# Re-paced precomputation of the w_down pair sums in DRAM (separate copy and accumulate schedules tied to the weight-load count), with a longer look-ahead in the last column pass

A Trainium2 kernel in Tile, reviewed for correctness before it was run.

## The reference

~~~python
import jax, jax.numpy as jnp
from jax import lax
import numpy as np
D_MODEL = 2048
BATCH = 1
SEQ = 256
DEPTH = 1
HEAD_DIM = 64
N_HEADS_SWA = 16
N_KV_SWA = 2
N_HEADS_FOX = 16
WINDOW = 128
BLOCK = 128
D_FF = 5632
CONV_WIDTH = 3
EPS = 1e-6
D_SWA = N_HEADS_SWA * HEAD_DIM
D_KV_SWA = N_KV_SWA * HEAD_DIM
D_FOX = N_HEADS_FOX * HEAD_DIM
D_MIX = D_SWA + D_FOX
D_IN = D_SWA + 2 * D_KV_SWA + 3 * D_FOX + N_HEADS_FOX
kernel_name = "hymba_swa_sink_fox_alibi_convffn"
def rmsnorm(x, g):
    xf = x.astype(jnp.float32)
    y = xf * lax.rsqrt(jnp.mean(xf * xf, axis=-1, keepdims=True) + EPS)
    return (y * g.astype(jnp.float32)).astype(x.dtype)
def alibi_slopes(n):
    return jnp.asarray(2.0 ** (-8.0 * np.arange(1, n + 1) / n), dtype=jnp.float32)
def swa_sink_attention(q, k, v, sinks):
    B, S, H, D = q.shape
    KV = k.shape[2]
    G = H // KV
    nB = S // BLOCK
    scale = 1.0 / np.sqrt(D)
    qb = q.reshape(B, nB, BLOCK, KV, G, D)
    def band(t):
        tp = jnp.pad(t, ((0, 0), (BLOCK, 0), (0, 0), (0, 0)))[:, :S]
        return jnp.concatenate([tp.reshape(B, nB, BLOCK, KV, D), t.reshape(B, nB, BLOCK, KV, D)], axis=2)
    kb, vb = band(k), band(v)
    s = jnp.einsum('bnqkgd,bnskd->bnkgqs', qb, kb).astype(jnp.float32) * scale
    q_loc = BLOCK + jnp.arange(BLOCK)
    k_loc = jnp.arange(2 * BLOCK)
    dist = (q_loc[:, None] - k_loc[None, :]).astype(jnp.float32)
    blk_start = jnp.arange(nB) * BLOCK - BLOCK
    k_abs = blk_start[:, None] + k_loc[None, :]
    mask = (dist >= 0)[None] & (dist < WINDOW)[None] & (k_abs >= 0)[:, None, :]
    slopes = alibi_slopes(H).reshape(KV, G)
    s = s - slopes[:, :, None, None] * dist
    s = jnp.where(mask[None, :, None, None], s, -jnp.inf)
    sink = sinks.astype(jnp.float32).reshape(KV, G)[None, None, :, :, None, None]
    m = jnp.maximum(jnp.max(s, axis=-1, keepdims=True), sink)
    p = jnp.exp(s - m)
    p = p / (jnp.sum(p, axis=-1, keepdims=True) + jnp.exp(sink - m))
    o = jnp.einsum('bnkgqs,bnskd->bnqkgd', p.astype(v.dtype), vb)
    return o.reshape(B, S, H, D)
def forgetting_attention(q, k, v, log_f):
    B, S, H, D = q.shape
    nB = S // BLOCK
    scale = 1.0 / np.sqrt(D)
    c = lax.cumsum(log_f, axis=1)
    cT = jnp.transpose(c, (0, 2, 1))
    qb = jnp.moveaxis(q.reshape(B, nB, BLOCK, H, D), 1, 0)
    cb = jnp.moveaxis(cT.reshape(B, H, nB, BLOCK), 2, 0)
    k_pos = jnp.arange(S)
    def one_block(args):
        q_blk, c_blk, n = args
        s = jnp.einsum('bqhd,bshd->bhqs', q_blk, k).astype(jnp.float32) * scale
        s = s + c_blk[..., None] - cT[:, :, None, :]
        q_pos = n * BLOCK + jnp.arange(BLOCK)
        s = jnp.where((q_pos[:, None] >= k_pos[None, :])[None, None], s, -jnp.inf)
        p = jax.nn.softmax(s, axis=-1)
        return jnp.einsum('bhqs,bshd->bqhd', p.astype(v.dtype), v)
    o = lax.map(one_block, (qb, cb, jnp.arange(nB)))
    return jnp.moveaxis(o, 0, 1).reshape(B, S, H, D)
def causal_dwconv(u, w, b):
    S = u.shape[1]
    up = jnp.pad(u, ((0, 0), (CONV_WIDTH - 1, 0), (0, 0)))
    y = b
    for kk in range(CONV_WIDTH):
        y = y + up[:, kk:kk + S] * w[kk]
    return y
def setup_inputs(seed: int = 0) -> dict:
    key = jax.random.key(seed)
    ks = jax.random.split(key, 17)
    f32 = jnp.float32
    nrm = lambda k, shape, s: jax.random.normal(k, shape, f32) * s
    gain = lambda k, n: 1.0 + 0.05 * jax.random.normal(k, (DEPTH, n), f32)
    return {
        "x": jax.random.normal(ks[0], (BATCH, SEQ, D_MODEL), f32),
        "pre_mix_g": gain(ks[1], D_MODEL),
        "w_in": nrm(ks[2], (DEPTH, D_MODEL, D_IN), D_MODEL ** -0.5),
        "b_forget": 2.0 + 0.5 * jax.random.normal(ks[3], (DEPTH, N_HEADS_FOX), f32),
        "sinks": nrm(ks[4], (DEPTH, N_HEADS_SWA), 1.0),
        "grp_swa_g": gain(ks[5], D_SWA),
        "grp_fox_g": gain(ks[6], D_FOX),
        "w_out": nrm(ks[7], (DEPTH, D_MIX, D_MODEL), D_MIX ** -0.5),
        "post_mix_g": gain(ks[8], D_MODEL),
        "pre_ffn_g": gain(ks[9], D_MODEL),
        "w_up": nrm(ks[10], (DEPTH, D_MODEL, 2 * D_FF), D_MODEL ** -0.5),
        "conv_w": nrm(ks[11], (DEPTH, CONV_WIDTH, 2 * D_FF), CONV_WIDTH ** -0.5),
        "conv_b": nrm(ks[12], (DEPTH, 2 * D_FF), 0.02),
        "w_down": nrm(ks[13], (DEPTH, D_FF, D_MODEL), D_FF ** -0.5),
        "post_ffn_g": gain(ks[14], D_MODEL),
    }
def reference(x, pre_mix_g, w_in, b_forget, sinks, grp_swa_g, grp_fox_g, w_out, post_mix_g,
              pre_ffn_g, w_up, conv_w, conv_b, w_down, post_ffn_g):
    B, S, _ = x.shape
    cuts = np.cumsum([D_SWA, D_KV_SWA, D_KV_SWA, D_FOX, D_FOX, D_FOX])
    for l in range(DEPTH):
        h = rmsnorm(x, pre_mix_g[l])
        proj = h @ w_in[l]
        q_a, k_a, v_a, q_b, k_b, v_b, f_b = jnp.split(proj, cuts, axis=-1)
        o_a = swa_sink_attention(q_a.reshape(B, S, N_HEADS_SWA, HEAD_DIM),
                                 k_a.reshape(B, S, N_KV_SWA, HEAD_DIM),
                                 v_a.reshape(B, S, N_KV_SWA, HEAD_DIM), sinks[l])
        log_f = jax.nn.log_sigmoid(f_b.astype(jnp.float32) + b_forget[l].astype(jnp.float32))
        o_b = forgetting_attention(q_b.reshape(B, S, N_HEADS_FOX, HEAD_DIM),
                                   k_b.reshape(B, S, N_HEADS_FOX, HEAD_DIM),
                                   v_b.reshape(B, S, N_HEADS_FOX, HEAD_DIM), log_f)
        o_a = rmsnorm(o_a.reshape(B, S, D_SWA), grp_swa_g[l])
        o_b = rmsnorm(o_b.reshape(B, S, D_FOX), grp_fox_g[l])
        mix = jnp.concatenate([o_a, o_b], axis=-1) @ w_out[l]
        x = x + rmsnorm(mix, post_mix_g[l])
        h = rmsnorm(x, pre_ffn_g[l])
        u = causal_dwconv(h @ w_up[l], conv_w[l], conv_b[l])
        gate, val = jnp.split(u, 2, axis=-1)
        y = (jax.nn.gelu(gate, approximate=True) * val) @ w_down[l]
        x = x + rmsnorm(y, post_ffn_g[l])
    return x
_drawn_inputs = setup_inputs
def setup_inputs(seed=0):
    import zlib
    import numpy as np
    out = dict(_drawn_inputs(seed))
    spreads = {}
    factors = {'conv_b': 3.541}
    for name, (base, spread) in spreads.items():
        noise = np.random.default_rng([zlib.crc32(name.encode()), seed]).standard_normal(out[name].shape)
        drawn = base * np.exp(spread * noise) if base else spread * noise
        out[name] = __import__('jax').numpy.asarray(drawn.astype(out[name].dtype))
    for name, factor in factors.items():
        out[name] = (out[name] * factor).astype(out[name].dtype)
    return out
~~~

## The kernel before

This version passed the check below.

Parts that the change does not touch are left out, as marked.

~~~python
from contextlib import ExitStack
import concourse.bass as bass
import concourse.tile as tile
from concourse import mybir
from concourse._compat import with_exitstack
from concourse.masks import make_identity
F32 = mybir.dt.float32
F32R = mybir.dt.float32r
BF16 = mybir.dt.bfloat16
AF = mybir.ActivationFunctionType
ALU = mybir.AluOpType
AX = mybir.AxisListType
PSUM = bass.MemoryType.PSUM
DRAM = bass.MemoryType.DRAM
P = 128
S = 256
D = 2048
DFF = 5632
H = 16
KT = D // P
EPS = 1e-6
NEG = -1e30
FHALF = 22
HOLD = 3
SKIP = 12
FAST = (0, 2, 4, 5, 6, 7)
@with_exitstack
def hybrid_layer(ctx: ExitStack, tc: tile.TileContext, x, pre_mix_g, w_in, b_forget, sinks,
                 grp_swa_g, grp_fox_g, w_out, post_mix_g, pre_ffn_g, w_up, conv_w, conv_b,
                 w_down, post_ffn_g, out):
    nc = tc.nc
    pe, act, dve, pool, sp = nc.tensor, nc.scalar, nc.vector, nc.gpsimd, nc.sync
    xf, of = x[0], out[0]
    w_in, w_out, w_up, w_down = w_in[0], w_out[0], w_up[0], w_down[0]
    conv_w = conv_w[0]
    const = ctx.enter_context(tc.tile_pool(name="const", bufs=1))
    main = ctx.enter_context(tc.tile_pool(name="main", bufs=1))
    wp = ctx.enter_context(tc.tile_pool(name="wp", bufs=4))
    small = ctx.enter_context(tc.tile_pool(name="small", bufs=4))
    ps = ctx.enter_context(tc.tile_pool(name="ps", bufs=1, space=PSUM))
    ctx.enter_context(tc.manual_schedule(engines={mybir.EngineType.PE}))
    def bank(tag="acc"):
        return ps.tile([P, 512], F32, tag=tag, bufs=4, name="bank_" + tag)
    now, todo = [0], {}
    def tick():
        now[0] += 1
        for f in todo.pop(now[0], []):
            f()
    def later(n, f):
        todo.setdefault(now[0] + n, []).append(f)
    UNIT = 1024
    WB = 5
    pair_sums, sum_steps, loads, paused = {}, [], [0], [False]
    def make_sums(half, u):
        k = half * FHALF + 2 * u
        chunks = slice(0, 2) if half else slice(0, 1)
        t13, t24 = (tc.dram_tile([P, D], F32, name=n) for n in ("t13", "t24"))
        pair_sums[half, u] = t13, t24
        (t1, t3), (t2, t4), (b11, b12), (b21, b22) = (
            [w.rearrange("p (s x c) -> p s x c", s=2, x=2)[:, :, x, :] for x in range(2)]
            for w in (t13, t24, *(w_down[(k + a) * P:(k + a + 1) * P, :] for a in range(2))))
        def put(to, src, ch=slice(0, 2)):
            return lambda: sp.dma_start(to[:, ch, :], src[:, ch, :])
        def add(to, src, ch=slice(0, 2)):
            return lambda: pool.dma_start(to[:, ch, :], src[:, ch, :], accum_op=ALU.add)
        return [put(t1, b11), put(t3, b22), add(t1, b12), add(t3, b12), put(t2, b22, chunks),
                put(t4, b21, chunks), add(t2, t1, chunks), add(t4, t2, chunks)]
    def w_load(src, a, c, pin=False):
        raw = wp.tile([P, UNIT], F32, tag="raw", bufs=5, name="raw")
        i = sp.dma_start(raw[:, :a * c].rearrange("p (a c) -> p a c", a=a), src)
        if pin:
            tc.keep_in_program_order(i)
        loads[0] += 1
        if loads[0] > SKIP and loads[0] * 5 % 13 < 5 and sum_steps and not paused[0]:
            tc.keep_in_program_order(sum_steps.pop(0)())
        return raw, a, c
    last = []
    for half in range(2):
        for u in FAST:
            steps = make_sums(half, u)
            sum_steps += steps[:2] + last + steps[2:7]
            last = steps[7:]
    sum_steps += last
    LOW = 56
    def w_parts(n, keep=None, still=False):
        if keep and keep[0] is None:
            return keep[1]
        if keep:
            return [keep[0].tile([P, UNIT], F32R, tag="h" + x, bufs=keep[1], name="w" + x)[:, :n]
                    for x in ("hi", "lo")]
        hi = wp.tile([P, UNIT], F32R, tag="whi", bufs=WB, name="whi")
        lo = wp.tile([P, UNIT + 128], F32R, tag="wlo", bufs=WB, name="wlo")
        c = LOW if still else 0
        return [hi[:, :n], lo[:, c:c + n]]
    def w_high(unit, keep=None, still=False):
        raw, a, c = unit
        n = a * c
        hi, lo = w_parts(n, keep, still)
        act.copy(hi, raw[:, :n])
        def low():
            dve.tensor_tensor(lo, raw[:, :n], hi.bitcast(F32), op=ALU.subtract)
        return [x.rearrange("p (a c) -> p a c", a=a) for x in (hi, lo)], low
    def w_split(unit, pin=False, keep=None, begun=None, between=None, still=False):
        raw, a, c = unit
        n = a * c
        hi, lo = begun or w_parts(n, keep, still)
        for i in range(2 if between else 1):
            cs = slice(i * 512, i * 512 + 512) if between else slice(0, n)
            if i:
                between()
            if not between or i:
                i1 = act.copy(hi[:, cs], raw[:, cs])
                if pin:
                    tc.keep_in_program_order(i1)
            i2 = dve.tensor_tensor(lo[:, cs], raw[:, cs], hi[:, cs].bitcast(F32), op=ALU.subtract)
            if pin:
                tc.keep_in_program_order(i2)
        return [x.rearrange("p (a c) -> p a c", a=a) for x in (hi, lo)]
    def w_unit(src, a, c, keep=None):
        return w_split(w_load(src, a, c), keep=keep)
    def w_rows(w, k0, a, c0, c):
        return w[k0 * P:(k0 + a) * P, c0:c0 + c].rearrange("(a p) c -> p a c", p=P)
    ident = const.tile([P, P], F32, tag="ident", name="ident")
    make_identity(nc, ident)
    ones = const.tile([P, P], F32, tag="ones", name="ones")
    pool.memset(ones, 1.0)
    mhalf = const.tile([P, 1], F32, tag="mhalf", name="mhalf")
    pool.memset(mhalf, -0.5)
    const.tile([P, 120], F32, tag="room", name="room_c")
    small.tile([P, 112], F32, tag="room", bufs=1, name="room_s")
    gpre = const.tile([16, P], F32, tag="gpre", name="gpre")
    act.dma_start(gpre, pre_mix_g.rearrange("o (a p) -> (o a) p", p=P))
    x_in = main.tile([P, 2, D], F32, tag="x", name="x_in")
    xv = xf.rearrange("(t p) c -> p t c", p=P)
    first = [[], []]
    head = wp.tile([P, UNIT], F32, tag="raw", bufs=5, name="raw")
    for i in range(2):
        cs = slice(i * 256, (i + 1) * 256)
        tc.keep_in_program_order(sp.dma_start(x_in[:, :, cs], xv[:, :, cs]))
        tc.keep_in_program_order(
            sp.dma_start(head[:, i * 512:(i + 1) * 512].rearrange("p (a c) -> p a c", a=2),
                         w_rows(w_in, i * 2, 2, 1024, 256)))
    first[0].append((head, 4, 256))
    first[1].append(w_load(w_rows(w_in, 0, 4, 0, 256), 4, 256, True))
    def first_load(c):
        cs = slice(c * 512, (c + 1) * 512)
        tc.keep_in_program_order(sp.dma_start(x_in[:, :, cs], xv[:, :, cs]))
        for i, c0 in enumerate((1024, 0)):
            first[i].append(w_load(w_rows(w_in, c * 4, 4, c0, 256), 4, 256, True))
    first_load(1)
    junk = const.tile([P, 512], BF16, tag="junk", bufs=1, name="junk")
# ... lines 152 to 157 left out
    gcol = const.tile([P, 48], F32, tag="gcol", name="gcol")
# ... lines 159 to 161 left out
    def rstd_of(ssq, n, out_tag):
        v = small.tile([P, 1], F32, tag="rv", name="rv")
        dve.tensor_scalar(v, ssq, 1.0 / n, EPS, op0=ALU.mult, op1=ALU.add)
        r = small.tile([P, 1], F32, tag=out_tag, bufs=2, name=out_tag)
        pool.tensor_tensor(r, v, mhalf, op=ALU.pow)
        return r
    hT = main.tile([P, KT, 512], F32R, tag="hT", name="hT")
    def to_T(srcs, t0, n, g0, pin=False):
        for part in range(2):
            for kt, tb in srcs:
# ... lines 172 to 178 left out
                if pin:
                    tc.keep_in_program_order(i)
    def diag_of(r):
        dg = small.tile([P, P], F32, tag="diag", bufs=2, name="diag")
        dve.tensor_scalar(dg, ident, r, None, op0=ALU.mult)
        return dg
    def row_of(dgs, bk):
        for t, dg in enumerate(dgs):
            pe.matmul(bk[:, t * P:(t + 1) * P], ones, dg, start=True, stop=True)
        return bk[:, 0:256]
    def unit_T(parts, u, banks, ticks=True, halves=False):
        hi, lo = parts
        def high(a):
# ... lines 192 to 195 left out
        def low(a):
            for m, b in enumerate(banks):
                pe.matmul(b[:, 256:512], lo[:, a, m * P:(m + 1) * P],
                          hT[:, u * 4 + a, 0:256], start=False, stop=False)
        high(0)
        high(1)
# ... lines 202 to 212 left out
    def proj_T(w, c0, banks):
        for v in (0, 2):
            parts = [w_split(w_load(w_rows(w, u * 4, 4, c0, 256), 4, 256), still=True)
                     for u in (v, v + 1)]
            steps = [(u, a) for u in range(2) for a in range(4)]
            def high(u, a):
                kt = (v + u) * 4 + a
# ... lines 220 to 222 left out
            def low(u, a):
                for m, b in enumerate(banks):
                    pe.matmul(b[:, 256:512], parts[u][1][:, a, m * P:(m + 1) * P],
                              hT[:, (v + u) * 4 + a, 0:256], start=False, stop=False)
            for n, (u, a) in enumerate(steps[:-1]):
                high(u, a)
                if n in (2, 5):
                    tick()
            for n, (u, a) in enumerate(steps):
                low(u, a)
                if n == 4:
                    tick()
            high(*steps[-1])
            tick()
    def proj_T4(w, c0, banks):
        parts = {}
        def get(*us):
            for u in us:
                parts[u] = w_split(w_load(w_rows(w, u * 4, 4, c0, 256), 4, 256), still=True)
# ... lines 242 to 246 left out
        def low(kt):
            u, a = divmod(kt, 4)
            for m, b in enumerate(banks):
                pe.matmul(b[:, 256:512], parts[u][1][:, a, m * P:(m + 1) * P],
                          hT[:, kt, 0:256], start=False, stop=False)
        get(0, 1)
        for kt in range(8):
            high(kt)
        for kt in range(8):
            low(kt)
        tick()
        get(2, 3)
        for kt in range(8, 16):
            low(kt)
        for kt in range(8, 16):
            high(kt)
    def mm3(b, lhs, t, hi, lo, cols, first, last):
        h, l = lhs[:, t * P:(t + 1) * P], lhs[:, 256 + t * P:256 + (t + 1) * P]
        for i, (a, r) in enumerate(((h, hi), (h, lo), (l, hi))):
            pe.matmul(b, a, r[:, cols], start=(first and i == 0), stop=(last and i == 2))
    def split(hi, lo, src):
        act.copy(hi, src)
        dve.tensor_tensor(lo, src, hi.bitcast(F32), op=ALU.subtract)
    with tc.tile_pool(name="mixp", bufs=1) as mp:
        oT = [mp.tile([P, 512], F32R, tag="oT", bufs=16, name=f"oT{j}") for j in range(16)]
        sqs = mp.tile([P, 2, S], F32, tag="sqs", name="sqs")
        att = tc.tile_pool(name="att", bufs=1)
        ap = att.__enter__()
        rpre, dpre = [], []
        sqx = [small.tile([P, 4], F32, tag=f"sqx{t}", bufs=1, name=f"sqx{t}") for t in range(2)]
# ... lines 277 to 289 left out
        def x_square(n):
            for _ in range(n):
                c, t = squares.pop(0)
                tc.keep_in_program_order(
                    act.activation(junk, x_in[:, t, c * 512:(c + 1) * 512], AF.Square,
                                   accum_out=sqx[t][:, c:c + 1]))
        scr = main.tile([P, 2 * D], F32, tag="y", name="scr")
# ... lines 297 to 306 left out
        begun = w_parts(UNIT, still=True)
        tc.keep_in_program_order(dve.tensor_copy(begun[0][:, 0:512], head[:, 0:512]))
        x_part(0, (0,), "acc")
        bkv = [bank("att"), bank("att")]
        bq0 = [bank(), bank()]
        for u in range(4):
            if u:
                parts = w_split(first[0][u], True, still=True)
            else:
                parts = w_split(first[0][u], True, begun=begun,
                                between=lambda: x_part(0, (1,), "acc"))
            if u < 2:
                first_load(u + 2)
            unit_T(parts, u, bkv, False, u == 0)
            if u:
                x_square((2, 3, 2)[u - 1])
# ... lines 323 to 327 left out
            else:
                for t in range(2):
                    st = small.tile([P, 1], F32, tag="st", name="st")
# ... lines 331 to 335 left out
        gst = const.tile([32, P], F32, tag="gst", name="gst")
        sp.dma_start(gst[0:16, :], pre_ffn_g.rearrange("o (a p) -> (o a) p", p=P))
        sp.dma_start(gst[16:24, :], grp_swa_g.rearrange("o (a p) -> (o a) p", p=P))
        sp.dma_start(gst[24:32, :], grp_fox_g.rearrange("o (a p) -> (o a) p", p=P))
        bfb = const.tile([P, H], F32, tag="bfb", name="bfb")
        sp.dma_start(bfb, b_forget[0].partition_broadcast(P))
        snk = const.tile([P, H], F32, tag="snk", name="snk")
        sp.dma_start(snk, sinks[0].partition_broadcast(P))
        nsnk = const.tile([P, H], F32, tag="nsnk", name="nsnk")
        pool.tensor_scalar(nsnk, snk, -1.0, None, op0=ALU.mult)
        def gains():
            gb2 = bank("att")
            pe.transpose(gb2[:, :32], gst, ident[:32, :32])
            dve.tensor_copy(gcol[:, 16:48], gb2[:, :32])
        later(5, gains)
        pool.iota(dist, pattern=[[-1, 256]], base=P, channel_multiplier=1,
                  allow_small_or_imprecise_dtypes=True)
        pool.affine_select(out=dist, in_=dist, compare_op=ALU.is_ge, fill=-NEG, base=P,
                           pattern=[[-1, 256]], channel_multiplier=1)
        pool.affine_select(out=dist, in_=dist, compare_op=ALU.is_ge, fill=-NEG, base=-1,
                           pattern=[[1, 256]], channel_multiplier=-1)
        for u, base in ((u0, 0), (u1, -P)):
            pool.memset(u, 1.0)
            pool.affine_select(out=u, in_=u, compare_op=ALU.is_ge, fill=0.0, base=base,
                               pattern=[[1, 256]], channel_multiplier=-1)
        vpa = ap.tile([P, 2, 2, P], F32R, tag="vpa", name="vpa")
        vpb = main.tile([P, 2, 2, 8, P], F32R, tag="x", name="vpb")
        NK = 3
        keys = ap.tile([P, 2 * NK, S], F32R, tag="keys", name="keys")
# ... lines 365 to 367 left out
        def evac_sum(b, dst, row):
            c = scratch()
            act.copy(c, b[:, 256:512])
            dve.tensor_tensor(dst, b[:, 0:256], c, op=ALU.add)
            pool.tensor_tensor(dst, dst, row, op=ALU.mult)
        def q_pair(b):
            q = scratch()
            evac_sum(b, q, rowq)
            qh = ap.tile([P, 256], F32R, tag="qh", bufs=6, name="qh")
            ql = ap.tile([P, 256], F32R, tag="ql", bufs=6, name="ql")
# ... lines 378 to 384 left out
        def attend(j, q, ki, values, table, h0, sink, at, shared=False):
# ... lines 386 to 388 left out
            def scores():
# ... lines 390 to 397 left out
                nm = small.tile([P, 2, 2], F32, tag="nm", name="nm")
# ... lines 399 to 404 left out
                rs = small.tile([P, 2, 2], F32, tag="rs", name="rs")
                if sink:
                    es = small.tile([P, 2, 2], F32, tag="es", name="es")
# ... lines 408 to 421 left out
            def transposes():
                p = st["p"]
                st["h"] = ap.tile([P, 2, 384], F32R, tag="ph", name="ph")
                st["l"] = ap.tile([P, 2, 384], F32R, tag="pl", name="pl")
# ... lines 426 to 430 left out
            def weighted():
# ... lines 432 to 435 left out
                if shared:
# ... lines 437 to 441 left out
                    low = ap.tile([64, 2, 256], F32, tag="olow", name="olow")
# ... lines 443 to 454 left out
            def pv():
                sq = ap.tile([P, 256], F32, tag="sqo", bufs=1, name="sqo")
# ... lines 457 to 468 left out
            def tables():
                st["p"] = ap.tile([P, 2, 384], F32, tag="p", bufs=2, name="p")
# ... lines 471 to 482 left out
        cq = ap.tile([P, 2, H], F32, tag="cq", name="cq")
        def fox_pair(p, q, ki, at):
            def table(t):
                cb = ap.tile([P, 2, 256], F32, tag="cb", bufs=2, name="cb")
# ... lines 487 to 528 left out
        z = ap.tile([P, 2, H], F32, tag="z", name="z")
# ... lines 530 to 552 left out
        az = ap.tile([P, 2, H], F32, tag="az", name="az")
# ... lines 554 to 556 left out
        lf = ap.tile([P, 2, H], F32, tag="lf", name="lf")
        dve.scalar_tensor_tensor(lf, z, 0.0, az, op0=ALU.min, op1=ALU.subtract)
        def cumsum():
# ... lines 560 to 567 left out
            pe.matmul(cb1[:, H:2 * H], u0[:, P:256], lf[:, 0, :], start=True, stop=False)
            pe.matmul(cb1[:, H:2 * H], u1[:, P:256], lf[:, 1, :], start=False, stop=True)
            dve.tensor_copy(cq, cb1[:, 0:2 * H].rearrange("p (t h) -> p t h", t=2))
        later(7, cumsum)
# ... lines 572 to 578 left out
        rstd_a, rstd_b = [], []
        later(30, lambda: group_rstd(0, rstd_a))
        for g in range(4):
            bq = [bank(), bank()]
# ... lines 583 to 586 left out
            for m in range(2):
                ki = (2 * g + m + 2) % NK
                k_pair(bk[m], ki)
                fox_pair(2 * g + m, qs[m], ki, stages(6, m))
        later(stages(6, 1)[2] + 4, lambda: group_rstd(1, rstd_b))
        mix_sb = main.tile([P, 2, D], F32, tag="y", name="mix_sb")
        mix = [[mix_sb[:, t, n * 512:(n + 1) * 512] for n in range(4)] for t in range(2)]
        def out_half(half, evac, chunks):
            for n in chunks:
                b2 = [bank(), bank()]
                for u in range(4):
# ... lines 598 to 610 left out
        hold = tc.tile_pool(name="hold", bufs=1)
        hp = hold.__enter__()
        gbc = hp.tile([P, D], F32, tag="gbc", name="gbc_mix")
        sp.dma_start(gbc, post_mix_g[0].partition_broadcast(P))
        x_sb = main.tile([P, 2, D], F32, tag="x", name="x_sb")
        for t in range(2):
            sp.dma_start(x_sb[:, t, :], xf[t * P:(t + 1) * P, :])
        msq = [small.tile([P, 5], F32, tag=f"msq{t}", bufs=1, name=f"msq{t}") for t in range(2)]
        def evac_b(t, n, b, h=None):
# ... lines 620 to 623 left out
            act.activation(junk[:, cs], m, AF.Square, accum_out=msq[t][:, i:i + 1])
            pool.tensor_tensor(m, m, gbc[:, n * 512:(n + 1) * 512][:, cs], op=ALU.mult)
        out_half(1, evac_b, range(2))
        hT2 = main.tile([P, KT, 512], F32R, tag="hT", name="hT2")
# ... lines 628 to 630 left out
        sq2 = [small.tile([P, 4], F32, tag=f"sqm{t}", bufs=1, name=f"sqm{t}") for t in range(2)]
        def mix_rstd(t):
            st = small.tile([P, 1], F32, tag="st", name="st_m")
# ... lines 634 to 659 left out
        def out_cols(n, t, cs):
# ... lines 661 to 663 left out
            return b
        order = tc.manual_schedule(engines={mybir.EngineType.Activation, mybir.EngineType.DVE,
                                            mybir.EngineType.Pool})
        order.__enter__()
        whole = slice(0, 512)
        kept = {2: [], 3: []}
        pieces = []
        for n in (2, 3):
            for u in range(4):
# ... lines 673 to 675 left out
                kept[n] += [(u * 2 + a, hi[:, a, :], lo[:, a, :]) for a in range(2)]
                if n == 3 and u == 3:
                    evac_b(0, 2, pieces[0])
            if n == 2:
                pieces.append(out_cols(2, 0, whole))
        gate = []
        def gate_unit(u):
            (hi, lo), low = w_high(w_load(w_rows(w_up, u * 4, 4, 0, 256), 4, 256),
                                       still=True)
            gate.extend((hi[:, i, :], lo[:, i, :]) for i in range(4))
            return low
        gate_unit(0)()
# ... lines 688 to 709 left out
        for n in range(4):
            residual(1, n)
        hold.__exit__(None, None, None)
    with tc.tile_pool(name="ffn", bufs=1) as fp:
        cst = fp.tile([88, 4, P], F32, tag="cst", name="cst")
# ... lines 715 to 717 left out
        cw = fp.tile([P, 4, 88], F32, tag="cw", name="cw")
        rowf = fp.tile([P, 256], F32, tag="rowf", name="rowf")
        def ffn_tables():
            for t in range(2):
                st2 = small.tile([P, 1], F32, tag="st", name="st_x")
# ... lines 723 to 731 left out
        NU = 4
        ubuf, rings, cnt = [], {}, [0]
        ROOM = 2080
        def conv_room():
            room = fp.tile([P, ROOM], F32, tag="room", name="room")
            ubuf[:] = [room[:, i * 258:(i + 1) * 258] for i in range(NU)]
            for u in ubuf:
                pool.memset(u[:, 0:2], 0.0)
            at = NU * 258
            rings["cs"] = [room[:, at + i * 256:at + (i + 1) * 256] for i in range(3)]
            room = fp.tile([P, 2 * UNIT], F32, tag="gates", name="room")
# ... lines 743 to 745 left out
        def from_ring(tag):
            r = rings[tag]
            r.append(r.pop(0))
            return r[-1]
        conv_room()
        y_sb = main.tile([P, 2, D], F32, tag="y", name="y_sb")
        def conv(b, ch, dst_tag):
            return conv_end(*conv_begin([(b, ch, dst_tag)])[0])
        def conv_begin(blocks):
            us, cs = [], []
# ... lines 756 to 760 left out
            for (b, _, _), u, c in zip(blocks, us, cs):
                dve.tensor_tensor(u[:, 2:258], b[:, 0:256], c, op=ALU.add)
                pool.tensor_tensor(u[:, 2:258], u[:, 2:258], rowf, op=ALU.mult)
            begun = []
            for (_, ch, tag), u in zip(blocks, us):
                y = from_ring(tag)
                act.activation(y, u[:, 2:258], AF.Identity, bias=cw[:, 3, ch:ch + 1],
                               scale=cw[:, 2, ch:ch + 1])
                begun.append((u, y, ch))
            return begun
        def conv_end(u, y, ch):
            dve.scalar_tensor_tensor(y, u[:, 1:257], cw[:, 1, ch:ch + 1], y, op0=ALU.mult,
                                     op1=ALU.add)
            dve.scalar_tensor_tensor(y, u[:, 0:256], cw[:, 0, ch:ch + 1], y, op0=ALU.mult,
                                     op1=ALU.add)
            return y
        def first_gate():
            banks = [bank(), bank()]
            def one(t, u):
# ... lines 780 to 782 left out
                def v(x):
                    return x.rearrange("p (h t c) -> p h t c", h=2, t=2)[:, :, t, :]
                for low in (False, True)[:1 if both and t == 0 else 2]:
                    for kt in range(u * 4, u * 4 + 4):
                        hi, lo = gate[kt]
                        for m, b in enumerate(banks):
                            ms = slice(m * P, (m + 1) * P)
                            if low:
                                pe.matmul(b[:, 256 + ls.start:256 + ls.stop], lo[:, ms],
                                          hT[:, kt, ls], start=False,
                                          stop=(t == 1 and kt == KT - 1))
                            else:
                                pe.matmul(v(b), hi[:, ms], v(hT[:, kt, :]),
                                          start=(t == 0 and kt == 0), stop=False)
            one(0, 0)
            one(0, 1)
# ... lines 799 to 813 left out
        def token_sums(g, to, y0, y1):
            s = fp.tile([P, 3, P], F32, tag="cst", name="s")
# ... lines 816 to 822 left out
            split(g[0][:, 0:256], g[0][:, 256:512], y0)
            split(to[:, :384], to[:, 384:], s.rearrange("p k c -> p (k c)"))
        def product(b, lh, ll, rhs, cols, first, last, to=None):
            hi, lo = rhs
            for i, (a, r) in enumerate(((lh, hi), (lh, lo), (ll, hi))):
                pe.matmul(b[:, to] if to else b, a, r[:, cols], start=(first and i == 0),
                          stop=(last and i == 2))
        def column_pass(G, sums, weights, some, order, k00, c0, load, parts, hold=1):
            left, right = slice(0, 512), slice(512, UNIT)
            ready_sums = k00 or c0 == 0
            fast = [u for u in order if u in some]
            plain = [u for u in order[:-hold] if u not in some]
            ready, started, held, banks = {}, set(), [], []
            def of(k, t):
                return G[k][:, t * P:(t + 1) * P], G[k][:, 256 + t * P:256 + (t + 1) * P]
            def first(bk):
                new = id(bk) not in started
                started.add(id(bk))
                return new
            def prepare(u):
                k = k00 + 2 * u
                if u not in some:
                    return [parts(load(w_rows(w_down, k + a, 1, c0, UNIT)), UNIT)
                            for a in range(2)]
                b11 = parts(load(w_rows(w_down, k, 1, c0, 512)), 512)
                w13, w24 = (w[:, c0:c0 + UNIT].rearrange("p (a c) -> p a c", a=1)
                            for w in weights[u])
                r13 = load(w13)
                r2 = load(w_rows(w_down, k + 1, 1, c0, UNIT))
                f13 = parts(r13, UNIT)
                if ready_sums:
                    r24 = load(w24)
                else:
                    r24 = r13
                    dve.tensor_tensor(r24[:, left], r2[:, right], r13[:, left], op=ALU.add)
                    dve.tensor_tensor(r24[:, right], r2[:, left], r24[:, left], op=ALU.add)
                b2 = parts(r2, UNIT)
                return b11, f13, b2, parts(r24, UNIT)
            def ahead(*us):
                for u in us:
                    ready[u] = prepare(u)
            def seven(u, forms, m1, m5, m7, m6, p2, p3, p4):
                k, end = 2 * u, u == fast[-1]
                b11, f13, b2, f24 = forms
                def s_of(j):
                    return of(k, 1) if j == 3 else [sums[u][:, i * 384 + j * P:i * 384 + (j + 1) * P]
                                                    for i in range(2)]
                steps = [(m1, of(k, 0), b11, left), (m5, s_of(3), f13, left),
                         (m7, s_of(0), f13, right), (p2, of(k + 1, 0), b2, left),
                         (p3, s_of(2), b2, right), (m6, s_of(1), f24, left),
                         (p4, of(k + 1, 1), f24, right)]
                if u == fast[0]:
                    steps = steps[0:3] + steps[5:] + steps[3:5]
                for bk, a, b, cols in steps:
                    product(bk, *a, b, cols, first(bk), end and bk in (m1, m5, m7, m6))
            def run(add_early):
                early, late = ([bank(tag) for _ in range(4)] for tag in ("acc", "att"))
                banks.extend(zip(late, (0, 0, 1, 1), (left, right, left, right)))
                for i, u in enumerate(order):
                    forms = ready.pop(u) if u in ready else prepare(u)
                    if u in some:
                        seven(u, forms, *early, *late[:3])
                        if u == fast[-1]:
                            ahead(*order[i + 1:i + 3])
                            add_early(*early)
                    elif i >= len(order) - hold:
                        held.extend((2 * u + a, forms[a]) for a in range(2))
                    else:
                        for a in range(2):
                            for bk, t, cols in banks:
                                product(bk, *of(2 * u + a, t), forms[a], cols, first(bk),
                                        hold > 1 and bk is late[3] and a == 1 and
                                        u == plain[-1])
                return late
            def block(i, bk=None, cols=None):
                b, t, c = banks[i]
                for n, (k, w) in enumerate(held):
                    product(bk or b, *of(k, t), w, cols or c, bk is not None and n == 0,
                            n == len(held) - 1, cols and slice(cols.start - 512, cols.stop - 512))
            return ahead, run, block
        raw_turns, split_turns, cycles = [], [], [None, None]
        def load(src):
            if not raw_turns:
                raw_turns.extend(cycles[0])
            raw, c = raw_turns.pop(0), src.shape[-1]
            if raw is None:
                return w_load(src, 1, c)[0]
            sp.dma_start(raw[:, :c].rearrange("p (a c) -> p a c", a=1), src)
            return raw
        def parts(src, n):
            if not split_turns:
                split_turns.extend(cycles[1])
            to = split_turns.pop(0)
            hi, lo = w_parts(n) if to is None else [x[:, :n] for x in to]
            split(hi, lo, src[:, :n])
            return hi, lo
        def column_passes():
            paused[0] = True
            extra = fp.tile([P, UNIT], F32, tag="extra", name="extra")
            raw_turns[:] = [None] * 5 + [extra] + [None] * 5
            split_turns[:] = [None] * 5
            cycles[:] = [extra], None
            weights = {u: pair_sums[half, u] for u in FAST}
            return [column_pass(G, sums, weights, FAST, order, half * FHALF, n * 512, load, parts,
                                hold)
                    for n, order, hold in
                    ((0, (1, 3, 0, 2, 4, 8, 5, 6, 7, 9, 10), 1),
                     (2, (0, 2, 4, 1, 5, 6, 7, 3, 8, 9, 10), HOLD) if half else
                     (2, (0, 2, 1, 4, 5, 3, 6, 7, 8, 9, 10), 1))]
        def more_places():
            slots = fp.tile([P, ROOM], F32R, tag="room", name="slots")
            slots = [slots[:, 32 + i * UNIT:32 + (i + 1) * UNIT] for i in range(2)]
            if half:
                more = main.tile([P, 8, UNIT], F32R, tag="hT", name="more")
                slots += [more[:, i, :] for i in range(8)]
            spare = fp.tile([P, 2, UNIT], F32, tag="gates", name="spare")
# ... lines 939 to 942 left out
        def early_sums(n):
            def add(m1, m5, m7, m6):
# ... lines 945 to 952 left out
                s = fp.tile([P, 512], F32, tag="cst", name="s")
# ... lines 954 to 963 left out
        ysq = [small.tile([P, 5], F32, tag=f"ysq{t}", bufs=1, name=f"ysq{t}") for t in range(2)]
        for half in range(2):
            G = [fp.tile([P, 512], F32R, tag="G", bufs=FHALF, name=f"G{j}") for j in range(FHALF)]
            sums = {}
            paused[0] = False
            if half:
                conv_room()
            for g in range(FHALF // 2):
                c0 = (half * (FHALF // 2) + g) * 256
                alt = g % 2
                if half == 0 and g == 0:
                    bg = first_gate()
                    order.__exit__(None, None, None)
                    bv = [bank(), bank()]
                    proj_T4(w_up, DFF + c0, bv)
# ... lines 979 to 997 left out
                for m in range(2):
# ... lines 999 to 1003 left out
                    ys.append(y)
                    if g not in FAST:
                        gt = G[g * 2 + m]
                        split(gt[:, 0:256], gt[:, 256:512], y)
                if g in FAST:
                    i = FAST.index(g)
                    if i == 0:
                        five = main.tile([P, 4 * UNIT], F32R, tag="x", name="sums")
                    if i < 5:
                        sums[g] = five[:, i * 768:(i + 1) * 768]
                    else:
                        sums[g] = fp.tile([P, 768], F32R, tag="sixth", name="sums6")
# ... lines 1016 to 1022 left out
            for n, (_, run, block) in zip((0, 2), passes):
                late = run(early_sums(n))
                if n == 0:
                    passes[1][0](0)
                elif not half:
                    inner.__exit__(None, None, None)
                else:
# ... lines 1030 to 1038 left out
        def gain(t, n, h=None, into=None):
            cs = slice(0, 512) if h is None else slice(h * 256, h * 256 + 256)
            ys = y_sb[:, t, n * 512:(n + 1) * 512][:, cs]
            pool.tensor_tensor(ys if into is None else into, ys,
                               gbf[n][:, cs], op=ALU.mult)
        def before_last(t, n):
            st = small.tile([P, 1], F32, tag="st", name="st_y")
            dve.tensor_reduce(st, ysq[t][:, 0:n], axis=AX.X, op=ALU.add)
            v = small.tile([P, 1], F32, tag="rv", name="rv")
            dve.tensor_scalar(v, st, 1.0 / D, EPS, op0=ALU.mult, op1=ALU.add)
            return v
        def rstd_y(t, n, v):
            v2 = small.tile([P, 1], F32, tag="rv", name="rv")
            dve.scalar_tensor_tensor(v2, ysq[t][:, n:n + 1], 1.0 / D, v, op0=ALU.mult, op1=ALU.add)
            r = small.tile([P, 1], F32, tag="ry", bufs=2, name="ry")
            pool.tensor_tensor(r, v2, mhalf, op=ALU.pow)
            return r
        def finish(t, cs, r, q, y=None):
# ... lines 1057 to 1063 left out
        x_back = main.tile([P, 2, D], F32, tag="x", name="x_back")
        for t in range(2):
            sp.dma_start(x_back[:, t, :], x_dram[t * P:(t + 1) * P, :])
        gbf = [fp.tile([P, 512], F32, tag="G", bufs=FHALF, name="gbc_ffn") for n in range(4)]
        for n in range(4):
            sp.dma_start(gbf[n], post_ffn_g[0][n * 512:(n + 1) * 512].partition_broadcast(P))
        gain(0, 0)
        gain(0, 1)
# ... lines 1072 to 1081 left out
        for n in range(2):
            finish(0, slice(n * 512, (n + 1) * 512), r, sp)
        block(2)
        down(1, 2, late[2])
        gain(1, 2)
        for n in range(2, 4):
            finish(0, slice(n * 512, (n + 1) * 512), r, sp)
        last = fp.tile([P, 256], F32, tag="last", name="last")
        for h in range(2):
# ... lines 1091 to 1097 left out
        r = rstd_y(1, 4, v)
        gain(1, 3, 1, last)
        for i, n in enumerate((512, 512, 512, 256, 256)):
            c = (0, 512, 1024, 1536, 1792)[i]
            finish(1, slice(c, c + n), r, (sp, act)[i % 2], last if i == 4 else None)
_INS = ['x', 'pre_mix_g', 'w_in', 'b_forget', 'sinks', 'grp_swa_g', 'grp_fox_g', 'w_out',
        'post_mix_g', 'pre_ffn_g', 'w_up', 'conv_w', 'conv_b', 'w_down', 'post_ffn_g']
_OUTS = [((1, 256, 2048), 'float32')]
def kernel(**inputs):
# ... lines 1107 to 1110 left out
    from concourse.bass_utils import run_bass_kernel_spmd as _run
    nc = _bacc.Bacc("TRN2", target_bir_lowering=False, num_devices=1)
    arrays, args = {}, []
    for name in _INS:
        a = _np.ascontiguousarray(inputs[name])
        arrays[f"in_{name}_dram"] = a
        args.append(nc.dram_tensor(f"in_{name}_dram", a.shape, _mybir.dt.from_np(a.dtype), kind="ExternalInput").ap())
    for i, (shape, dtype) in enumerate(_OUTS):
        dt = _mybir.dt.from_np(_np.dtype(dtype))
        args.append(nc.dram_tensor(f"out_{i}_dram", shape, dt, kind="ExternalOutput").ap())
# ... lines 1121 to 1126 left out
~~~

## The change

The DRAM sums used by the seven-product down projection were issued as one mixed list of copies and accumulating DMAs, one step on a fixed fraction of the weight loads. The new version splits that list. All plain copies are spread over weight loads 13 to 90, in proportion to their size, and the accumulating DMAs over loads 112 to 281, once every copy has been issued. The last column pass of the second half also prepares four units, not two, after its final fast unit, so that their loads and splits are ready before the tail of the pass.

~~~diff
--- before.py
+++ after.py
@@ -21,9 +21,10 @@
 EPS = 1e-6
 NEG = -1e30
 FHALF = 22
 HOLD = 3
-SKIP = 12
+COPIES = (13, 91, 14 / 13)
+ADDS = (112, 282, 9 / 16)
 FAST = (0, 2, 4, 5, 6, 7)
 @with_exitstack
 def hybrid_layer(ctx: ExitStack, tc: tile.TileContext, x, pre_mix_g, w_in, b_forget, sinks,
                  grp_swa_g, grp_fox_g, w_out, post_mix_g, pre_ffn_g, w_up, conv_w, conv_b,
@@ -49,9 +50,10 @@
     def later(n, f):
         todo.setdefault(now[0] + n, []).append(f)
     UNIT = 1024
     WB = 5
-    pair_sums, sum_steps, loads, paused = {}, [], [0], [False]
+    pair_sums, loads, paused = {}, [0], [False]
+    copies, adds, owed = [], [], {}
     def make_sums(half, u):
         k = half * FHALF + 2 * u
         chunks = slice(0, 2) if half else slice(0, 1)
         t13, t24 = (tc.dram_tile([P, D], F32, name=n) for n in ("t13", "t24"))
@@ -59,29 +61,40 @@
         (t1, t3), (t2, t4), (b11, b12), (b21, b22) = (
             [w.rearrange("p (s x c) -> p s x c", s=2, x=2)[:, :, x, :] for x in range(2)]
             for w in (t13, t24, *(w_down[(k + a) * P:(k + a + 1) * P, :] for a in range(2))))
         def put(to, src, ch=slice(0, 2)):
-            return lambda: sp.dma_start(to[:, ch, :], src[:, ch, :])
+            return ch.stop, lambda: sp.dma_start(to[:, ch, :], src[:, ch, :])
         def add(to, src, ch=slice(0, 2)):
-            return lambda: pool.dma_start(to[:, ch, :], src[:, ch, :], accum_op=ALU.add)
-        return [put(t1, b11), put(t3, b22), add(t1, b12), add(t3, b12), put(t2, b22, chunks),
-                put(t4, b21, chunks), add(t2, t1, chunks), add(t4, t2, chunks)]
+            return ch.stop, lambda: pool.dma_start(to[:, ch, :], src[:, ch, :],
+                                                   accum_op=ALU.add)
+        copies.extend([put(t1, b11), put(t3, b22), put(t2, b22, chunks), put(t4, b21, chunks)])
+        return [add(t1, b12), add(t3, b12), add(t2, t1, chunks), add(t4, t2, chunks)]
+    def begin_some(steps, span):
+        begin, end, pace = span
+        if begin <= loads[0] < end:
+            owed[span] = owed.get(span, 0) + pace
+            while steps and owed[span] >= steps[0][0]:
+                size, step = steps.pop(0)
+                owed[span] -= size
+                tc.keep_in_program_order(step())
     def w_load(src, a, c, pin=False):
         raw = wp.tile([P, UNIT], F32, tag="raw", bufs=5, name="raw")
         i = sp.dma_start(raw[:, :a * c].rearrange("p (a c) -> p a c", a=a), src)
         if pin:
             tc.keep_in_program_order(i)
         loads[0] += 1
-        if loads[0] > SKIP and loads[0] * 5 % 13 < 5 and sum_steps and not paused[0]:
-            tc.keep_in_program_order(sum_steps.pop(0)())
+        if not paused[0]:
+            begin_some(copies, COPIES)
+            if not copies:
+                begin_some(adds, ADDS)
         return raw, a, c
     last = []
     for half in range(2):
         for u in FAST:
             steps = make_sums(half, u)
-            sum_steps += steps[:2] + last + steps[2:7]
-            last = steps[7:]
-    sum_steps += last
+            adds += steps[:1] + last + steps[1:3]
+            last = steps[3:]
+    adds += last
     LOW = 56
     def w_parts(n, keep=None, still=False):
         if keep and keep[0] is None:
             return keep[1]
@@ -882,9 +895,9 @@
                     forms = ready.pop(u) if u in ready else prepare(u)
                     if u in some:
                         seven(u, forms, *early, *late[:3])
                         if u == fast[-1]:
-                            ahead(*order[i + 1:i + 3])
+                            ahead(*order[i + 1:i + (5 if hold > 1 else 3)])
                             add_early(*early)
                     elif i >= len(order) - hold:
                         held.extend((2 * u + a, forms[a]) for a in range(2))
                     else:
~~~

## The check

The check is the build for the chip, then a run in the instruction-level simulator with its race detector on. The run must end, and the outputs must be finite and agree with the reference within bounds. The ways it can end:

A. it passes
B. a data race: two accesses to the same memory (SBUF, PSUM or DRAM) that nothing orders, a PSUM bank conflict among them
C. a semaphore race: a wait that different increments can meet, or an increment or clear that is not ordered with a wait and can change what the wait sees
D. deadlock or hang: instructions wait on each other for ever, whether the build finds the cycle, the simulator stops, or the run times out
E. NaN or inf turns up in an output or on the way
F. wrong values: finite, but they differ from the reference by more than the check allows
G. a read of memory that was never written or still holds another tile's data, or an access out of bounds
H. the build refuses the kernel: no space, an operand or instruction that the hardware rules do not allow, or a check of the builder such as low-precision accumulation
I. the chip stops the program with an error

## The review, before the run

**Copy pacing (least trusted).** `make_sums` runs for 2 halves and 6 units.
- A half-0 unit adds copies of size 2, 2, 1, 1. A half-1 unit adds 2, 2, 2, 2.
- The total is 6·6 + 6·8 = 84.
- `COPIES = (13, 91, 14 / 13)` admits `loads[0]` from 13 to 90, which is 78 calls. 78 · 14/13 is exactly 84, so there is no slack, and `owed` is a float.

The double nearest 14/13 lies below it. The fraction 1/13 has the 12-bit period 000100111011. After 52 bits the remainder is 3/13 of a unit, so it rounds down and the pace is short by (3/13)·2^-52. Every intermediate value is a multiple of 2^-52. Only sums of 2 or more can round, to multiples of 2^-51, and subtracting a size is exact.

Following `while steps and owed[span] >= steps[0][0]` call by call:
- At call 13 `owed` should be 2 but is 2 − 3·2^-52, so that copy slips to call 14.
- The same slip occurs at calls 26, 39, 52 and 65, with deficits of 5, 7, 9 and 13 units.
- Rounding moves the value by one unit at calls 15, 30 and 41 (up) and at 54 and 67 (down).
- At call 78 `owed` is 2 − 17·2^-52, and the head of the list has size 2. The test is false.

Load 91 is outside the span, so the last copy is never issued. That copy is `put(t4, b21, chunks)` for half 1, unit 7. No shown code drains the list afterwards.

**Consequence for the adds.** `if not copies: begin_some(adds, ADDS)` stays false for the whole kernel. No `accum_op=ALU.add` DMA is ever issued.
- Every t13 keeps bare b11 and b22. Every written t24 part keeps bare b22 and b21, so the seven products use the wrong weights from half 0 on. Those values are finite.
- In half 1, `ready_sums` is true and `prepare(7)` runs `r24 = load(w24)`. The t4 columns of that DRAM tile have no writer. That load reads the simulator's NaN fill.
- A write to t2 exists. The build has no evident reason to refuse a partly written tile.

**Add pacing.** 9/16 is exact in binary. 170 calls give 95.6 against 84, so about 20 loads may be lost to `paused`. The order t1, then t2 += t1, then t4 += t2 in the next unit is kept, and all copies would precede it. This would be sound if it ever started.

**Longer look-ahead.** With `hold > 1`, fast unit 7 is at index 6, and `order[7:11]` is 3, 8, 9, 10: eight split pairs.
- The sequence of `load` and `parts` calls is unchanged. Only units 9 and 10 move ahead of unit 3's matmuls and of `add_early`.
- The second half has ten explicit slots (five hi/lo pairs) besides `WB = 5` pool pairs. If the omitted cycle uses both, eight live pairs fit in ten, with no overwrite of a held form and no slot cycle. The omitted lines leave some doubt.
- Raw tiles are released once split, so more loads only queue.

**Banks and starts.** Bank allocation, `started`, and the start and stop flags in `seven`, `product` and `block` are untouched. PE stays in program order.

**DRAM ordering.** Tile tracks the DRAM tiles as before, and no manual semaphore is added. Keeping copies on SP and accumulates on Pool matches the Trainium skill's DMA: Bandwidth & Descriptors page, which makes accumulation SWDGE only.

**Closures and shapes.** `put` and `add` bind `to`, `src` and `ch` per call. `ch.stop` equals the number of 512-column blocks moved. Views and dtypes are as before.

The missing copy and the missing adds are certain from the arithmetic. The doubt is how they show first: as NaN, as a reported unwritten read, or, if DRAM scratch were zero, as finite wrong values. NaN on the way is the most likely.

Chances: A 5%, B 2%, C 1%, D 5%, E 43%, F 16%, G 25%, H 2%, I 1%.

Forecast: E

## The result

The version produced NaN or inf.

~~~text
NonfiniteError: t24_97 has 65536 nan elements, 50%
~~~

## The repair

A later version passed the same check. Against the failing version:

~~~diff
--- before.py
+++ after.py
@@ -16,19 +16,19 @@
 S = 256
 D = 2048
 DFF = 5632
 H = 16
 KT = D // P
 EPS = 1e-6
 NEG = -1e30
 FHALF = 22
 HOLD = 3
-COPIES = (13, 91, 14 / 13)
+COPIES = (13, 91, 9 / 8)
 ADDS = (112, 282, 9 / 16)
 FAST = (0, 2, 4, 5, 6, 7)
 @with_exitstack
 def hybrid_layer(ctx: ExitStack, tc: tile.TileContext, x, pre_mix_g, w_in, b_forget, sinks,
                  grp_swa_g, grp_fox_g, w_out, post_mix_g, pre_ffn_g, w_up, conv_w, conv_b,
                  w_down, post_ffn_g, out):
     nc = tc.nc
     pe, act, dve, pool, sp = nc.tensor, nc.scalar, nc.vector, nc.gpsimd, nc.sync
     xf, of = x[0], out[0]
@@ -75,19 +75,19 @@
             while steps and owed[span] >= steps[0][0]:
                 size, step = steps.pop(0)
                 owed[span] -= size
                 tc.keep_in_program_order(step())
     def w_load(src, a, c, pin=False):
         raw = wp.tile([P, UNIT], F32, tag="raw", bufs=5, name="raw")
         i = sp.dma_start(raw[:, :a * c].rearrange("p (a c) -> p a c", a=a), src)
         if pin:
             tc.keep_in_program_order(i)
-        loads[0] += 1
+        loads[0] += not paused[0]
         if not paused[0]:
             begin_some(copies, COPIES)
             if not copies:
                 begin_some(adds, ADDS)
         return raw, a, c
     last = []
     for half in range(2):
         for u in FAST:
             steps = make_sums(half, u)
@@ -1043,18 +1043,19 @@
                     dve.tensor_tensor(y_of(1, 3), late[3], y_of(1, 3), op=ALU.add)
                     break
                 for i in range(4):
                     block(i)
                     t, c = divmod(i, 2)
                     if half:
                         down(t, n + c, late[i])
                     else:
                         dve.tensor_tensor(y_of(t, n + c), late[i], y_of(t, n + c), op=ALU.add)
+        assert not copies and not adds
         def gain(t, n, h=None, into=None):
             cs = slice(0, 512) if h is None else slice(h * 256, h * 256 + 256)
             ys = y_sb[:, t, n * 512:(n + 1) * 512][:, cs]
             pool.tensor_tensor(ys if into is None else into, ys,
                                gbf[n][:, cs], op=ALU.mult)
         def before_last(t, n):
             st = small.tile([P, 1], F32, tag="st", name="st_y")
             dve.tensor_reduce(st, ysq[t][:, 0:n], axis=AX.X, op=ALU.add)
             v = small.tile([P, 1], F32, tag="rv", name="rv")
~~~

## Which parts matter

Each of these was run through the same check:

- only the part of the repair at lines 25 to 25 (from `COPIES = (13, 91, 14 / 13)`) of the failing version: gave wrong values ("output 0 (1, 256, 2048): relative error 2.237e-01 (under 2e-2 is asked for); farthest at (0, 0, 989): 1.907921552658081 for -1.4619429111480713")
- only the part of the repair at lines 84 to 84 (from `loads[0] += 1`) of the failing version: produced NaN or inf, as before
- only the part of the repair at lines 1052 to 1052 (from `def gain(t, n, h=None, into=None):`) of the failing version: was refused by the build ("AssertionError:  /   line 1136, in kernel: hybrid_layer(tc, *args) /   line 1052, in hybrid_layer: assert not copies and not adds")
- the repair without its part at lines 25 to 25 (from `COPIES = (13, 91, 14 / 13)`) of the failing version: was refused by the build ("AssertionError:  /   line 1136, in kernel: hybrid_layer(tc, *args) /   line 1052, in hybrid_layer: assert not copies and not adds")
- the repair without its part at lines 84 to 84 (from `loads[0] += 1`) of the failing version: was refused by the build ("AssertionError:  /   line 1136, in kernel: hybrid_layer(tc, *args) /   line 1052, in hybrid_layer: assert not copies and not adds")
- the repair without its part at lines 1052 to 1052 (from `def gain(t, n, h=None, into=None):`) of the failing version: passed the check

## Why

**The message.** `make_sums` creates each `t24` as `tc.dram_tile([P, D], F32, name=n)`, which is 128 × 2048 = 262144 elements. The tool reports 65536 NaN elements as 50%, so it looked at 131072 elements, or 128 × 1024. That is the size of one `load(w24)`, whose source is `w[:, c0:c0 + UNIT]`. The NaN part is 128 × 512. In the view `"p (s x c) -> p s x c"` each 1024-column chunk holds 512 columns of t2 and then 512 of t4, so one of the two was never written.

**The missing copy.** The copies total 6 × 6 + 6 × 8 = 84. `COPIES = (13, 91, 14 / 13)` admits the 78 load counts 13 to 90, and 78 × 14/13 is exactly 84. The double nearest 14/13 is low by (3/13)·2^-52, and each call adds it to `owed[span]`. Over 78 calls the drift is 18·2^-52, and the few sums that round move it by one such unit each.

At load 90 `owed[span]` is therefore just under 2 while the last step has size 2. The test `owed[span] >= steps[0][0]` fails, and load 91 is outside the span. The step left over is the last in `copies`: `put(t4, b21, chunks)` of half 1, unit 7. In half 1 `ready_sums` is true, so `r24 = load(w24)` reads those t4 columns, which nothing has written.

Because `copies` never empties, `if not copies:` also keeps every add from being issued.

**A second fault behind it.** `loads[0] += 1` also ran while `paused[0]` was set, when `begin_some` is skipped. Those loads used up counts of `ADDS = (112, 282, 9 / 16)`. The adds also total 84 and need 150 calls (150 × 9/16 = 84.4) of the 170 in the span, which leaves 20 to spare.

With only the `COPIES` line repaired, the run gave finite wrong values, relative error 2.237e-01. With the whole repair but the `loads[0]` line, the build stopped at `assert not copies and not adds`. At 9/8 the copies are gone after 75 calls (84.375), so it was adds that remained. More than 20 counts of the span must have fallen in paused loads.

**The repair.**
- `COPIES = (13, 91, 9 / 8)` removes the NaN. 9/8 is exact in binary and leaves three calls spare.
- `loads[0] += not paused[0]` stops the pause from using up the add span. Alone it still gave NaN. The repair without it is refused, as is the repair without the `COPIES` line.
- The assert cures nothing. Alone it turns the fault into a build refusal, and the repair without it passed.

The first two lines are a cure for these counts: every step is issued. The longer `ahead(...)` look-ahead is unchanged in the passing version and has nothing to do with the failure.

**Not settled.** The name `t24_97` is not tied to a unit by anything shown; the placing rests on the arithmetic. The message does not say which of the two half-1 column passes read it, though code order puts `c0` = 0 first. Which adds remained, and how many loads the paused passes make, depends partly on lines left out.

## On a chip

It would do harm: the missing copy and the missing adds are decided in Python while the program is built, so the chip would run a program without them and multiply by wrong weights. The run with only `COPIES` repaired shows that adds left out give finite values far out of bounds. What the unwritten t4 columns would hold in HBM is shown by nothing here, so NaN itself is not certain there; the rest follows from the code and that run.

## The review in hindsight

The review was right in letter and cause. The deciding step was following `while steps and owed[span] >= steps[0][0]` in doubles after noticing that 78 · 14/13 leaves no slack. It named the copy left over and the t4 columns of half 1, unit 7, which fits a report of half of a 1024-column read.

It has a real flaw. On the adds it wrote "170 calls give 95.6 against 84, so about 20 loads may be lost to `paused`" and then "This would be sound if it ever started." The slack of 20 was right, but the number of paused loads was never held against it. The shown code had the hazard: `loads[0] += 1` stands outside `if not paused[0]:`, `load` calls `w_load` whenever its turn is `None`, and `column_passes` sets ten such turns per half after `paused[0] = True`. The full count needs `more_places`, which is partly left out, so the place should have been left open. The run with only the `COPIES` line repaired shows it was not sound.

## What to carry to other kernels

When work is issued by a running quota inside a window, compare calls × pace with the total in the arithmetic the program uses. A pace that is not exact in binary, with no slack, can lose the last step.

Check whether the counter which bounds the window can advance inside it while the quota is skipped; a counter that runs on through a pause eats the slack. An assert at build time that the queues are empty turns lost steps into a build refusal, as it did here for both faults.
